# A change to a kernel

A Trainium2 kernel in Tile for eight cores. Each change is traced through the code before it is run; then its result is given, and at the end why.

## The inputs

From the reference program:

~~~python
D_MODEL = 1024
BATCH = 1
SEQ = 1024
DEPTH = 2
HEAD_DIM = 64
EPS = 1e-6
SWA_Q_HEADS = 8
SWA_KV_HEADS = 2
SWA_GROUP = SWA_Q_HEADS // SWA_KV_HEADS
WINDOW = 128
BLOCK = 128
SWA_WIDTH = SWA_Q_HEADS * HEAD_DIM
KV_WIDTH = SWA_KV_HEADS * HEAD_DIM
SSM_WIDTH = D_MODEL // 2
SSM_GROUP_CH = 16
SSM_GROUPS = SSM_WIDTH // SSM_GROUP_CH
SSM_STATE = 64
DT_MIN = 0.001
DT_MAX = 0.1
EVEN_IN = SWA_WIDTH + 2 * KV_WIDTH + SSM_WIDTH
EVEN_MIX = SWA_WIDTH + SSM_WIDTH
SB_HEADS = D_MODEL // HEAD_DIM
SB_WIDTH = SB_HEADS * HEAD_DIM
SB_BLOCK = 128
D_FF = -(-8 * D_MODEL // (3 * 256)) * 256
N_EVEN = (DEPTH + 1) // 2
N_ODD = DEPTH // 2
kernel_name = "hybrid_swa_s5_stickbreaking_trunk"
~~~

The reference program's inputs, by name, type and shape, before any split over the cores:

~~~text
x: bfloat16 [1, 1024, 1024]
even_norm: bfloat16 [1, 1024]
even_w_in: bfloat16 [1, 1024, 1280]
q_norm: bfloat16 [1, 64]
k_norm: bfloat16 [1, 64]
sinks: bfloat16 [1, 8]
ssm_a_re: bfloat16 [1, 32, 64]
ssm_a_im: bfloat16 [1, 32, 64]
ssm_b_re: bfloat16 [1, 32, 64, 16]
ssm_b_im: bfloat16 [1, 32, 64, 16]
ssm_c_re: bfloat16 [1, 32, 16, 64]
ssm_c_im: bfloat16 [1, 32, 16, 64]
ssm_d: bfloat16 [1, 512]
ssm_log_dt: bfloat16 [1, 32]
ssm_w_glu: bfloat16 [1, 512, 512]
ssm_b_glu: bfloat16 [1, 512]
even_w_out: bfloat16 [1, 1024, 1024]
odd_norm: bfloat16 [1, 1024]
odd_w_in: bfloat16 [1, 1024, 3072]
odd_w_out: bfloat16 [1, 1024, 1024]
ffn_norm: bfloat16 [2, 1024]
ffn_w_gate: bfloat16 [2, 1024, 2816]
ffn_w_up: bfloat16 [2, 1024, 2816]
ffn_w_down: bfloat16 [2, 2816, 1024]
~~~

## The kernel

This version passes the check below. Parts that the changes do not touch are left out, as marked.

~~~python
import concourse.bass as bass
import concourse.tile as tile
from concourse import mybir
from concourse.replica_groups import get_cc_xor_peer_info
F32, BF16, I32 = mybir.dt.float32, mybir.dt.bfloat16, mybir.dt.int32
AF = mybir.ActivationFunctionType
ALU = mybir.AluOpType
AX = mybir.AxisListType
ET = mybir.EngineType
GROUPS = [list(range(8))]
P = 128
D = 1024
KB = 8
DFF = 2816
EPS = 1e-6
TWO_PI = 6.283185
RND = 12582912.0
DBG = None
def input_shard_spec():
    c8 = ("core_a", "core_b", "hbm")
    return {
        "x": (None, c8, None),
# ... lines 23 to 32 left out
def kernel(tc, ins, outs):
    nc = tc.nc
    out = outs[0]
    V, S, G, T = nc.vector, nc.scalar, nc.gpsimd, nc.tensor
    def dbg(name, ap):
        if DBG is not None:
            DBG(nc, name, ap)
    with (
        tc.sbuf_pool(name="const", bufs=1) as const,
        tc.sbuf_pool(name="wgu", bufs=4) as wgu,
        tc.sbuf_pool(name="wdn", bufs=3) as wdn,
        tc.sbuf_pool(name="keep", bufs=1) as keep,
    ):
        psum = tc.psum_pool(name="ps", bufs=8)
        ps = psum.__enter__()
        pid = nc.sync.partition_id()
        def bank(name):
            return ps.tile([P, 512], F32, name=name, tag="b")
        def bank16(name):
            return ps.tile([P, 1024], BF16, name=name, tag="b")
        def warm_up(n, src):
            w = bank("warm")
            for _ in range(n):
                T.matmul(w[:, 0 : src.size() // P], lhsT=ident[:], rhs=src, start=True, stop=True)
        history = []
        def load(dst, src, after=()):
            d = nc.sync.dma_start(out=dst, in_=src)
            for x in (*history[-3:-2], *after):
                if x is not None:
                    tc.add_manual_dep(d.ins, x.ins.name, mybir.DependencyInfo(mybir.DependencyClass.Sync, mybir.DependencyReason.DATA))
            history.append(d)
        def ffn_tiles(l):
            wgv = ins["ffn_w_gate"][l].rearrange("(k p) n -> p k n", p=P)
            wuv = ins["ffn_w_up"][l].rearrange("(k p) n -> p k n", p=P)
            wdv = ins["ffn_w_down"][l].rearrange("(k p) n -> p k n", p=P)
            gu, dn, todo, late = [], [], [], []
            for j in range(6):
                w = 512 if j < 5 else 256
                t = wgu.tile([P, 2, KB, 512], BF16, name=f"gu{l}_{j}", tag="gu")
                for i, src in enumerate((wgv, wuv)):
                    for kh in range(2):
                        todo.append((t[:, i, 4 * kh : 4 * kh + 4, 0:w], src[:, 4 * kh : 4 * kh + 4, 512 * j : 512 * j + w]))
                gu.append(t)
                pool = wdn if l == 0 or j < 3 else wdx
                t = pool.tile([P, w // P, D], BF16, name=f"dn{l}_{j}", tag="dn" if l == 0 or j < 5 else "dn5", bufs=None if l == 0 or j < 3 else 2 if j < 5 else 1)
                late.append([(t[:, kh : kh + 2, :], wdv[:, 4 * j + kh : 4 * j + kh + 2, :]) for kh in range(0, w // P, 2)])
                dn.append(t)
                if j > 0:
                    todo += late.pop(0)
            return gu, dn, todo + late[0]
        ph1 = tc.sbuf_pool(name="ph1", bufs=1)
        p1 = ph1.__enter__()
        wg = p1.tile([P, 4, 512], BF16, name="wg")
        wo = p1.tile([P, 8, D], BF16, name="wo")
        gu0, dn0, todo0 = ffn_tiles(0)
        mix0 = tc.sbuf_pool(name="mix0", bufs=1)
        m0 = mix0.__enter__()
        f32t = lambda nm, shp, tag=None: m0.tile(shp, F32, name=nm, tag=tag or nm)
        b16t = lambda nm, shp, tag=None: m0.tile(shp, BF16, name=nm, tag=tag or nm)
        ur = b16t("ur", [P, 8, 64])
        vb = b16t("vb", [P, 8, 64])
        qr = b16t("qr", [P, 8, P])
        kr = b16t("kr", [P, 8, 256])
        nfq = f32t("nfq", [P, 8, 1])
        ysb = b16t("ysb", [P, 8, 64])
        osb = b16t("osb", [P, 8, 64])
        yr = keep.tile([P, 512], BF16, name="yr")
        orr = keep.tile([P, 512], BF16, name="orr")
        ro = keep.tile([P, 8, P], BF16, name="ro")
        xo = keep.tile([P, D], BF16, name="xo")
        prj = tc.sbuf_pool(name="prj", bufs=1)
        mp = prj.__enter__()
        win = mp.tile([P, KB, 1280], BF16, name="win")
        xh = mp.tile([P, KB, P], BF16, name="xh")
        xl = mp.tile([P, KB, P], BF16, name="xl")
        order = tc.manual_schedule(engines={ET.PE, ET.Activation, ET.DVE, ET.Pool, ET.SP})
        order.__enter__()
        bc = lambda ap, shape: ap.to_broadcast(shape)
        rows_a = b16t("rows_a", [P, P])
        c_in = b16t("c_in", [48, 4, 64])
        rows_g = b16t("rows_g", [8, P])
        d_in = b16t("d_in", [4, 16])
        dt_in = b16t("dt_in", [2, 2])
        b_re = b16t("b_re", [P, 2, 16])
        b_im = b16t("b_im", [P, 2, 16])
        gq = b16t("gq", [P, 64])
        gk = b16t("gk", [P, 64])
        snk = b16t("snk", [P, 1])
        rows_n = const.tile([24, P], BF16, name="rows_n")
# ... lines 122 to 127 left out
        dma = nc.sync.dma_start
        first = [
            lambda: dma(out=rows_a[32:34, :], in_=ins["ssm_a_re"][0].rearrange("(j g) n -> j (g n)", g=2)),
            lambda: dma(out=rows_a[64:66, :], in_=ins["ssm_a_im"][0].rearrange("(j g) n -> j (g n)", g=2)),
# ... lines 132 to 138 left out
        S.dma_start(out=rows_g[:], in_=ins["even_norm"][0].rearrange("(k p) -> k p", p=P))
        S.dma_start(out=dt_in[:], in_=ins["ssm_log_dt"][0].rearrange("(j g) -> j g", g=2))
        for k in range(KB):
            dma(out=win[:, k, :], in_=wv[:, k, :])
            if k < len(first):
                first[k]()
        dma(out=gq[:], in_=ins["q_norm"][:, :].to_broadcast([P, 64]))
        dma(out=gk[:], in_=ins["k_norm"][:, :].to_broadcast([P, 64]))
        for _ in range(2):
            load(*todo0.pop(0))
        dma(out=snk[:], in_=ins["sinks"][:, :].to_broadcast([P, 1]))
        dma(out=rows_n[0:16, :], in_=ins["ffn_norm"][:, :].rearrange("l (k p) -> (l k) p", p=P))
        dma(out=rows_n[16:24, :], in_=ins["odd_norm"][0].rearrange("(k p) -> k p", p=P))
        dma(out=bglu[:], in_=ins["ssm_b_glu"][:, :])
        ident = const.tile([P, P], BF16, name="ident")
        G.memset(ident[:], 1.0)
        G.affine_select(out=ident[:], in_=ident[:], pattern=[[-1, P]], compare_op=ALU.is_equal, fill=0.0, base=0, channel_multiplier=1)
        m05 = const.tile([P, 10], F32, name="m05")
        V.memset(m05[:], -0.5)
        halfpi = const.tile([P, 1], F32, name="halfpi")
        V.memset(halfpi[:], TWO_PI / 4)
        cnt_i = m0.tile([P, 145], I32, name="cnt_i")
# ... lines 161 to 164 left out
        G.tensor_copy(out=cnt[:], in_=cnt_i[:])
        mask = b16t("mask", [P, 2, 256])
        NEG = -1e30
        G.memset(mask[:], 0.0)
        G.memset(mask[:, 1, 0:P], NEG)
        G.affine_select(out=mask[:, 0, 0:P], in_=mask[:, 0, 0:P], pattern=[[1, P]], compare_op=ALU.is_gt, fill=NEG, base=0, channel_multiplier=-1)
# ... lines 171 to 177 left out
        V.memset(h[:], 0.0)
        def rsqrt(v, y, t, ss, scale, filler=()):
            filler = list(filler)
            def fill():
                if filler:
                    filler.pop(0)()
            V.tensor_scalar(out=v, in0=ss, scalar1=scale, scalar2=EPS, op0=ALU.mult, op1=ALU.add)
            fill()
            V.tensor_scalar(out=y.bitcast(I32), in0=v.bitcast(I32), scalar1=-0.5, scalar2=1597463007.0, op0=ALU.mult, op1=ALU.add)
# ... lines 187 to 194 left out
            for f in filler:
                f()
        def rpow(out, ss, n, count):
            G.tensor_scalar(out=out, in0=ss, scalar1=count * EPS, scalar2=None, op0=ALU.add)
            G.tensor_tensor(out=out, in0=out, in1=m05[:, 0:n], op=ALU.pow)
# ... lines 200 to 204 left out
        S.activation(xh[:].rearrange("p k t -> p (k t)"), xo[:], AF.Square, accum_out=ssx[:])
        rpow(rx[:], ssx[:], 1, D)
        G.tensor_scalar(out=rx[:], in0=rx[:], scalar1=32.0, scalar2=None, op0=ALU.mult)
        gp_, tpx = bank16("gp_"), bank16("tpx")
        gev = f32t("gev", [P, KB])
        still = wrev_r[:].rearrange("p a b c -> p (a b c)")
        warm_up(4, still)
        T.transpose(gp_[:, 0:8], rows_g[:], ident[0:8, 0:8])
        for k in range(KB):
            T.transpose(tpx[:, k * P : k * P + P], xo[:, k * P : k * P + P], ident[:])
        V.tensor_copy(out=rows_a[0:2, :].rearrange("j (g n) -> j g n", g=2), in_=bc(dt_in[:].unsqueeze(2), [2, 2, 64]))
        V.tensor_copy(out=gev[:], in_=gp_[:, 0:8])
        def x_split(hf, ks_):
            for k in ks_:
                V.scalar_tensor_tensor(out=xl[:, k, :], in0=tpx[:, k * P : k * P + P], scalar=gev[:, k : k + 1], in1=xh[:, k, :], op0=ALU.mult, op1=ALU.subtract)
        def x_high(hf):
            V.tensor_tensor(out=xh[:, 4 * hf : 4 * hf + 4, :], in0=tpx[:, 512 * hf : 512 * hf + 512].rearrange("p (k t) -> p k t", k=4), in1=bc(gev[:, 4 * hf : 4 * hf + 4].unsqueeze(2), [P, 4, P]), op=ALU.mult)
        pu_, pk_, pq_ = bank("pu_"), bank("pk_"), bank("pq_")
        def project(k):
            st, sp = k == 0, k == KB - 1
            if sp:
                T.matmul(pu_[:], lhsT=xh[:, k, :], rhs=win[:, k, 768:1280], start=st, stop=sp)
            T.matmul(pk_[:, 0:256], lhsT=xh[:, k, :], rhs=win[:, k, 512:768], start=st, stop=False)
            if sp:
                T.matmul(pk_[:, 0:P], lhsT=xl[:, k, :], rhs=win[:, k, 512:640], start=False, stop=sp)
            if not sp:
                T.matmul(pu_[:], lhsT=xh[:, k, :], rhs=win[:, k, 768:1280], start=st, stop=sp)
            T.matmul(pq_[:], lhsT=xh[:, k, :], rhs=win[:, k, 0:512], start=st, stop=False)
            if not sp:
                T.matmul(pk_[:, 0:P], lhsT=xl[:, k, :], rhs=win[:, k, 512:640], start=False, stop=sp)
            T.matmul(pq_[:], lhsT=xl[:, k, :], rhs=win[:, k, 0:512], start=False, stop=sp)
        warm_up(3, still)
        x_high(0)
        x_split(0, (0, 1, 2))
        x_high(1)
        V.tensor_copy(out=rows_a[96:100, :].rearrange("g (s p) -> g s p", s=8), in_=bc(d_in[:].unsqueeze(1), [4, 8, 16]))
        project(0)
        project(1)
        smp = bank16("smp")
        T.transpose(smp[:, 0:P], rows_a[:], ident[:])
        project(2)
        x_split(0, (3,))
        smv = f32t("smv", [P, P])
        V.tensor_copy(out=smv[:], in_=smp[:, 0:P])
# ... lines 249 to 252 left out
        NT_ = 145
# ... lines 254 to 256 left out
        V.tensor_tensor(out=den[:], in0=ar, in1=ar, op=ALU.mult)
        V.tensor_tensor(out=t2[:], in0=ai, in1=ai, op=ALU.mult)
        V.tensor_tensor(out=den[:], in0=den[:], in1=t2[:], op=ALU.add)
        V.tensor_tensor(out=ex[:], in0=ar, in1=dt_[:], op=ALU.mult)
        V.scalar_tensor_tensor(out=fr[:], in0=ai, scalar=0.15915494309189535, in1=dt_[:], op0=ALU.mult, op1=ALU.mult)
        for j in range(2):
            V.tensor_scalar(out=mgx[:, j, :], in0=cnt[:, 0:17], scalar1=ex[:, j : j + 1], scalar2=None, op0=ALU.mult)
        V.reciprocal(out=den[:], in_=den[:])
# ... lines 265 to 271 left out
        V.tensor_scalar(out=r1[:], in0=tt[:], scalar1=RND, scalar2=-RND, op0=ALU.add, op1=ALU.add)
        V.tensor_tensor(out=ca[:], in0=ar, in1=den[:], op=ALU.mult)
        V.tensor_tensor(out=cb[:], in0=ai, in1=den[:], op=ALU.mult)
        V.tensor_tensor(out=tt[:], in0=tt[:], in1=r1[:], op=ALU.subtract)
        x_split(1, (5,))
        V.tensor_scalar(out=r1[:], in0=tt[:], scalar1=0.25, scalar2=RND, op0=ALU.add, op1=ALU.add)
        V.scalar_tensor_tensor(out=r1[:], in0=r1[:], scalar=-RND, in1=tt[:], op0=ALU.add, op1=ALU.subtract)
# ... lines 279 to 291 left out
        V.tensor_copy(out=c_re[:], in_=cpv[:, :, 0:16])
        V.tensor_copy(out=c_im[:], in_=cpv[:, :, 32:48])
        lr, li = f32t("lr", [P, 2, 17]), f32t("li", [P, 2, 17])
        V.tensor_tensor(out=li[:], in0=mg[:], in1=sn[:, :, 0:17], op=ALU.mult)
        V.tensor_tensor(out=lr[:], in0=mg[:], in1=cs[:, :, 0:17], op=ALU.mult)
        m8 = f32t("m8", [P, 4, P])
        G.memset(m8[:, :, 0:1], 0.0)
        def cmul(nm, xr, xi, yr, yi, shp, eng, outr, outi, conj=None):
            a, b, c, d = [m0.tile(shp, F32, name=nm + e, tag=f"cm{e}_{shp[1]}_{eng is G}")[:] for e in "abcd"]
            step = lambda o, p, q, op: (lambda: eng.tensor_tensor(out=o, in0=p, in1=q, op=op))
            return [
                step(a, xr, yr, ALU.mult), step(b, xi, yi, ALU.mult), step(c, xr, yi if conj is None else conj, ALU.mult),
                step(outr, a, b, ALU.subtract), step(d, xi, yr, ALU.mult), step(outi, c, d, ALU.add if conj is None else ALU.subtract),
            ]
# ... lines 306 to 315 left out
        G.tensor_tensor(out=gqk[:], in0=gq[:], in1=gk[:], op=ALU.mult)
        G.tensor_scalar(out=gqk[:], in0=gqk[:], scalar1=0.125, scalar2=None, op0=ALU.mult)
        G.tensor_scalar(out=cni[:], in0=c_im[:], scalar1=-1.0, scalar2=None, op0=ALU.mult)
        V.tensor_scalar(out=lm1[:], in0=lr[:, :, 1], scalar1=-1.0, scalar2=None, op0=ALU.add)
# ... lines 320 to 360 left out
        S.copy(out=qs[:, :, 0, :], in_=pqv)
        for f in wrev[0][0:4]:
            f()
        V.tensor_reduce(out=sks[:], in_=sqk[:], axis=AX.X, op=ALU.add)
        rpow(fk[:], sks[:], 2, 64)
        G.tensor_scalar(out=fk[:], in0=fk[:], scalar1=rx[:], scalar2=8.0, op0=ALU.mult, op1=ALU.mult)
# ... lines 367 to 370 left out
        V.tensor_tensor(out=qs[:, :, 1, :], in0=pqv, in1=qs[:, :, 0, :], op=ALU.subtract)
# ... lines 372 to 374 left out
        V.tensor_copy(out=ks[:, :, 0], in_=kn2)
        m3[1][0]()
        V.tensor_tensor(out=ks[:, :, 1], in0=kn2, in1=ks[:, :, 0], op=ALU.subtract)
# ... lines 378 to 384 left out
        S.copy(out=uc[:], in_=ur[:].rearrange("p s (g q) -> p g s q", g=4))
# ... lines 386 to 390 left out
        V.tensor_copy(out=u[:].rearrange("p a b -> p (a b)"), in_=up[:, 0:512])
# ... lines 392 to 402 left out
        t, src = todo0[0]
# ... lines 404 to 406 left out
        V.tensor_reduce(out=sqs[:], in_=sq[:], axis=AX.X, op=ALU.add)
        S.copy(out=kts[:], in_=ktp[:, 0:512].rearrange("p (i a) -> p i a", i=2))
        V.tensor_copy(out=v2[:].rearrange("p a b -> p (a b)"), in_=v2p[:, 0:512])
# ... lines 410 to 440 left out
        for _ in range(3):
# ... lines 442 to 445 left out
        f32a = lambda nm, shp, tag=None: ma.tile(shp, F32, name=nm, tag=tag or nm)
        b16a = lambda nm, shp, tag=None: ma.tile(shp, BF16, name=nm, tag=tag or nm)
# ... lines 448 to 461 left out
        V.tensor_tensor(out=za[:], in0=xpv[:, 0], in1=ct, op=ALU.mult)
        V.tensor_tensor(out=zb[:], in0=xpv[:, 1], in1=st, op=ALU.mult)
        V.tensor_tensor(out=zc[:], in0=xpv[:, 1], in1=ct, op=ALU.mult)
        V.tensor_tensor(out=zd[:], in0=xpv[:, 0], in1=st, op=ALU.mult)
        V.tensor_tensor(out=z[:, 0], in0=za[:], in1=zb[:], op=ALU.add)
        V.tensor_tensor(out=z[:, 1], in0=zc[:], in1=zd[:], op=ALU.subtract)
        gs = f32a("gs", [P, 2, 2, P])
        V.tensor_tensor_scan(out=gs[:].rearrange("p a b c -> p (a b c)"), data0=m8[:].rearrange("p a c -> p (a c)"), data1=z[:].rearrange("p a b c -> p (a b c)"), initial=0.0, op0=ALU.mult, op1=ALU.add)
# ... lines 470 to 477 left out
        def scores(i):
            scs[i] = bank(f"sc{i}")
            for n in (2 * i, 2 * i + 1):
                o = scs[i][:, 256 * (n % 2) : 256 * (n % 2) + 256]
                T.matmul(o, lhsT=ident[:], rhs=mask[:, 1 if n == 0 else 0, :], start=True, stop=False)
                k0 = max(n - 1, 0)
                for e in range(2):
                    T.matmul(o[:, 256 - (n + 1 - k0) * P :], lhsT=qr[:, n, :], rhs=kr[:, k0 : n + 1, e * P : e * P + P], start=False, stop=(e == 1))
        def rowmax(i, steps=(0, 1)):
            m = mx[:, 2 * i : 2 * i + 2]
            if 0 in steps:
                V.reduce_max(out=m, in_=scs[i][:].rearrange("p (n k) -> p n k", n=2), axis=AX.X)
            if 1 not in steps:
                return
            V.tensor_tensor(out=m, in0=m, in1=nfq[:, 2 * i : 2 * i + 2, 0], op=ALU.mult)
            V.tensor_scalar(out=m, in0=m, scalar1=nsnk[:], scalar2=None, op0=ALU.min)
        def exps(i):
            for n in (2 * i, 2 * i + 1):
                S.activation(pr[:, n, :], scs[i][:, 256 * (n % 2) : 256 * (n % 2) + 256], AF.Exp, scale=fq[:, n : n + 1], bias=mx[:, n : n + 1], accum_out=rs[:, n : n + 1])
        def denom(hf):
            h4 = slice(4 * hf, 4 * hf + 4)
            V.scalar_tensor_tensor(out=rs[:, h4], in0=rs[:, h4], scalar=0.25, in1=es[:, h4], op0=ALU.mult, op1=ALU.add)
            V.reciprocal(out=rs[:, h4], in_=rs[:, h4])
        ptps, ptts, opp = {}, {}, {}
        def pflip(i):
            ptps[i] = bank16(f"ptp{i}")
            ptts[i] = b16a(f"pt{i}", [P, 4, P])
            for n2 in range(2):
                for b in range(2):
                    T.transpose(ptps[i][:, (2 * n2 + b) * P : (2 * n2 + b + 1) * P], pr[:, 2 * i + n2, b * P : b * P + P], ident[:])
        def pcopy(i, eng):
            eng(out=ptts[i][:].rearrange("p a b -> p (a b)"), in_=ptps[i][:, 0:512])
        def pv(i):
            if i % 2 == 0:
                opp[i // 2] = bank(f"op{i // 2}")
            for n in (2 * i, 2 * i + 1):
                o = opp[i // 2][:, (n % 4) * 64 : (n % 4) * 64 + 64]
                if n > 0:
                    T.matmul(o, lhsT=ptts[i][:, 2 * (n % 2), :], rhs=vb[:, n - 1, :], start=True, stop=False)
                T.matmul(o, lhsT=ptts[i][:, 2 * (n % 2) + 1, :], rhs=vb[:, n, :], start=(n == 0), stop=True)
        def oout(hf):
            h4 = slice(4 * hf, 4 * hf + 4)
            return V.tensor_tensor(out=osb[:, h4, :], in0=opp[hf][:, 0:256].rearrange("p (n d) -> p n d", n=4), in1=bc(rs[:, h4].unsqueeze(2), [P, 4, 64]), op=ALU.mult)
        warm_up(6, u[:].rearrange("p a b -> p (a b)"))
        scores(0)
        V.tensor_tensor(out=za[:], in0=gs[:, 0], in1=ct, op=ALU.mult)
        G.tensor_tensor(out=zc[:], in0=gs[:, 1], in1=ct, op=ALU.mult)
        G.tensor_scalar(out=snk4[:], in0=snk[:], scalar1=-1.3862943611198906, scalar2=None, op0=ALU.add)
        G.tensor_scalar(out=nsnk[:], in0=snk[:], scalar1=-1.0, scalar2=None, op0=ALU.mult)
        G.tensor_scalar(out=fq[:], in0=nfq[:, :, 0], scalar1=-1.0, scalar2=None, op0=ALU.mult)
        V.tensor_tensor(out=zb[:], in0=gs[:, 1], in1=st, op=ALU.mult)
        V.tensor_tensor(out=zd[:], in0=gs[:, 0], in1=st, op=ALU.mult)
        V.tensor_tensor(out=h[:, 0, :, 1 : P + 1], in0=za[:], in1=zb[:], op=ALU.subtract)
        V.tensor_tensor(out=h[:, 1, :, 1 : P + 1], in0=zc[:], in1=zd[:], op=ALU.add)
# ... lines 532 to 534 left out
        for j in range(2):
            for g2 in range(2):
                T.matmul(yp[g2][:, j * P : j * P + P], lhsT=u[:, 2 * j + g2, :], rhs=m1[:, 2 * j + g2, :], start=True, stop=False)
                T.matmul(yp[g2][:, j * P : j * P + P], lhsT=u[:, 2 * j + g2, :], rhs=dmat[:, 2 * j + g2, :], start=False, stop=False)
            if j == 0:
                warm_up(5, u[:].rearrange("p a b -> p (a b)"))
            for ri, m in enumerate((m3r, m3i)):
                for g2 in range(2):
                    r0 = 64 * g2
                    T.matmul(yp[g2][:, j * P : j * P + P], lhsT=h[r0 : r0 + 64, ri, j, 0:P], rhs=m[r0 : r0 + 64, j, :, :].rearrange("p t q -> p (t q)"), start=False, stop=(ri == 1))
        scores(2)
        scores(3)
        rowmax(1, (0,))
        y2, yt = f32a("y2", [P, 2, 256]), f32a("yt", [P, 2, 256])
        for g2 in range(2):
            S.activation(y2[:, g2, :], yp[g2][:, 0:256], AF.Square, scale=0.044715**0.5)
        for g2 in range(2):
            if g2 == 0:
                exps(0)
            V.scalar_tensor_tensor(out=y2[:, g2, :], in0=y2[:, g2, :], scalar=1.0, in1=yp[g2][:, 0:256], op0=ALU.add, op1=ALU.mult)
        rowmax(1, (1,))
        S.activation(yt[:], y2[:], AF.Tanh, scale=0.7978845608028654)
        exps(1)
        S.activation(es[:, 0:4], mx[:, 0:4], AF.Exp, bias=snk4[:])
        rowmax(2, (0,))
        pflip(0)
        warm_up(2, wo[:, 4, 0:512])
        for g2 in range(2):
            for j in range(2):
                gate_y = V.scalar_tensor_tensor(out=ysb[:, :, 32 * j + 16 * g2 : 32 * j + 16 * g2 + 16], in0=yt[:, g2, P * j : P * j + P].rearrange("p (t q) -> p t q", t=8), scalar=1.0, in1=yp[g2][:, P * j : P * j + P].rearrange("p (t q) -> p t q", t=8), op0=ALU.add, op1=ALU.mult)
        rowmax(2, (1,))
        exps(2)
        cc1 = tc.collective(replica_groups=GROUPS, shared_outs=[yr[:], orr[:]], sems=2)
        cc = cc1.__enter__()
        inc = cc.remote_dma_broadcast_einops(yr[:].rearrange("p (r f) -> p r f", r=8), ysb[:], remote_sem=cc.sems[0], rearrange="R (S c) s f -> S (c s) R f", sizes={"c": 16, "s": 8})
        cc.wait_inc(cc.sems[0], inc, acquire=[yr[:]])
        rnp = bank16("rnp")
        T.transpose(rnp[:, 0:24], rows_n[:], ident[0:24, 0:24])
        rowmax(3)
        exps(3)
        S.activation(es[:, 4:8], mx[:, 4:8], AF.Exp, bias=snk4[:])
        gn = const.tile([P, 24], F32, name="gn")
        S.copy(out=gn[:], in_=rnp[:, 0:24])
        g_ffn, g_odd = [gn[:, 0:8], gn[:, 8:16]], gn[:, 16:24]
        pcopy(0, V.tensor_copy)
        def flip4(nm, src, first=S.copy):
            tp = bank16(nm + "p")
            dst = p1.tile([P, 4, P], BF16, name=nm)
            for k in range(4):
                T.transpose(tp[:, k * P : k * P + P], src[:, k * P : k * P + P], ident[:])
            first(out=dst[:, 0:2].rearrange("p a b -> p (a b)"), in_=tp[:, 0:256])
            V.tensor_copy(out=dst[:, 2:4].rearrange("p a b -> p (a b)"), in_=tp[:, 256:512])
            return dst
        pflip(1)
        gp = bank("gp")
        T.matmul(gp[:], lhsT=ones1[:], rhs=bglu[:], start=True, stop=False)
        warm_up(1, wo[:, 4, 0:512])
        pcopy(1, V.tensor_copy)
        pflip(2)
        yT = flip4("yT", yr, V.tensor_copy)
        warm_up(2, wo[:, 4, 0:512])
        pcopy(2, V.tensor_copy)
        denom(0)
        pv(0)
        pv(1)
        warm_up(2, wo[:, 4, 0:512])
        pflip(3)
        pcopy(3, S.copy)
        oout(0)
        for k in range(4):
            T.matmul(gp[:], lhsT=yT[:, k, :], rhs=wg[:, k, :], start=False, stop=(k == 3))
        pv(2)
        pv(3)
        denom(1)
        gate_o = oout(1)
        inc = cc.remote_dma_broadcast_einops(orr[:].rearrange("p (r f) -> p r f", r=8), osb[:], remote_sem=cc.sems[1], rearrange="R p S f -> S p R f")
        cc.wait_inc(cc.sems[1], inc, acquire=[orr[:]])
        cc1.__exit__(None, None, None)
        dbg("ysb", ysb[:])
        dbg("osb", osb[:])
        for t in halves:
            load(*t, after=[gate_y])
        for t in todo0:
            load(*t, after=[gate_o])
        th = p1.tile([P, 512], BF16, name="th")
        yg = p1.tile([P, 512], BF16, name="yg")
        for hf in range(2):
            c = slice(256 * hf, 256 * hf + 256)
            S.activation(th[:, c], gp[:, c], AF.Tanh, scale=0.25)
            V.scalar_tensor_tensor(out=yg[:, c], in0=th[:, c], scalar=1.0, in1=yr[:, c], op0=ALU.add, op1=ALU.mult)
        warm_up(2, wo[:, 4, 0:512])
        ygT = flip4("ygT", yg)
        xp1 = [bank(f"xp1{hf}") for hf in range(2)]
        for k in range(4):
            if k == 2:
                oT = flip4("oT", orr)
            for hf in range(2):
                T.matmul(xp1[hf][:], lhsT=ygT[:, k, :], rhs=wo[:, 4 + k, hf * 512 : hf * 512 + 512], start=(k == 0), stop=False)
        for hf in range(2):
            for k in range(4):
                T.matmul(xp1[hf][:], lhsT=oT[:, k, :], rhs=wo[:, k, hf * 512 : hf * 512 + 512], start=False, stop=(k == 3))
        x1 = keep.tile([P, D], F32, name="x1", tag="xa")
        x1b = keep.tile([P, D], BF16, name="x1b", tag="xb")
        for hf in range(2):
            V.scalar_tensor_tensor(out=x1b[:, hf * 512 : hf * 512 + 512], in0=xp1[hf][:], scalar=0.25, in1=xo[:, hf * 512 : hf * 512 + 512], op0=ALU.mult, op1=ALU.add)
        order.__exit__(None, None, None)
        att.__exit__(None, None, None)
        mix0.__exit__(None, None, None)
        ph1.__exit__(None, None, None)
        wdx_ = tc.sbuf_pool(name="wdx", bufs=3)
        wdx = wdx_.__enter__()
        ph2 = tc.sbuf_pool(name="ph2", bufs=1)
        p2 = ph2.__enter__()
        wo1 = p2.tile([P, 8, D], BF16, name="wo1")
        wq = p2.tile([P, KB, 384], BF16, name="wq")
        wqv = ins["odd_w_in"][0].rearrange("(k p) n -> p k n", p=P)
        wo1v = ins["odd_w_out"][0].rearrange("(r p) n -> p r n", p=P)
        for i in range(3):
            load(wq[:, :, i * P : i * P + P], wqv[:, :, bass.ds(i * D + pid * P, P)], after=history[-2:-1] if i == 0 else ())
        KS = (1, 1, 2, 2, 2)
        cols0 = [(0, 512), (512, 896), (896, 1024)]
        def norm_t(pool, nm, xr, gain):
            hn = pool.tile([P, D], BF16, name=nm + "hn")
            s1 = pool.tile([P, 4], F32, name=nm + "s1")
            for i, (a, e) in enumerate(cols0):
                S.activation(hn[:, a:e], xr[:, a:e], AF.Square, accum_out=s1[:, i : i + 1])
            V.tensor_scalar(out=s1[:, 3:4], in0=s1[:, 0:1], scalar1=s1[:, 1:2], scalar2=D * EPS, op0=ALU.add, op1=ALU.add)
            r = pool.tile([P, 1], F32, name=nm + "r")
            G.tensor_tensor(out=r[:], in0=s1[:, 3:4], in1=s1[:, 2:3], op=ALU.add)
            G.tensor_tensor(out=r[:], in0=r[:], in1=m05[:, 0:1], op=ALU.pow)
            S.activation(warm1[:], s1[:, 2:3], AF.Sigmoid)
            ht = [pool.tile([P, n, P], BF16, name=nm + f"ht{i}") for i, n in enumerate(KS)]
            tps = [bank16(nm + f"tp{i}") for i in range(len(KS))]
            def normalise(i):
                k0, n = sum(KS[:i]), KS[i]
                V.tensor_scalar(out=hn[:, k0 * P : (k0 + n) * P], in0=xr[:, k0 * P : (k0 + n) * P], scalar1=r[:], scalar2=32.0, op0=ALU.mult, op1=ALU.mult)
                for k in range(n):
                    T.transpose(tps[i][:, k * P : k * P + P], hn[:, (k0 + k) * P : (k0 + k + 1) * P], ident[:])
            def gain_(i):
                k0, n = sum(KS[:i]), KS[i]
                V.tensor_tensor(out=ht[i][:], in0=tps[i][:, 0 : n * P].rearrange("p (k t) -> p k t", k=n), in1=bc(gain[:, k0 : k0 + n].unsqueeze(2), [P, n, P]), op=ALU.mult)
            with tc.manual_schedule(engines={ET.PE, ET.DVE}):
                warm_up(10, x1b[:, 0:512])
                normalise(0)
                normalise(1)
                warm_up(2, x1b[:, 0:512])
                for i in range(2, len(KS)):
                    gain_(i - 2)
                    normalise(i)
                    warm_up(1, x1b[:, 0:512])
                gain_(len(KS) - 2)
                gain_(len(KS) - 1)
            return ht
        def ffn(l, xb, gu, dn, cols, finish, residual):
            with tc.sbuf_pool(name=f"ffn{l}", bufs=2) as fp:
                ht = []
                with tc.manual_schedule(engines={ET.PE, ET.Activation, ET.DVE}):
                    for i in range(2):
                        tp = bank16(f"xt{l}_{i}")
                        t = fp.tile([P, 4, P], BF16, name=f"ht{l}_{i}")
                        for k in range(4):
                            T.transpose(tp[:, k * P : k * P + P], xb[:, (4 * i + k) * P : (4 * i + k + 1) * P], ident[:])
                        for k in range(2):
                            S.activation(t[:, k, :], tp[:, k * P : k * P + P], AF.Copy, scale=g_ffn[l][:, 4 * i + k : 4 * i + k + 1])
                        V.tensor_tensor(out=t[:, 2:4, :], in0=tp[:, 256:512].rearrange("p (k t) -> p k t", k=2), in1=g_ffn[l][:, 4 * i + 2 : 4 * i + 4].unsqueeze(2).to_broadcast([P, 2, P]), op=ALU.mult)
                        ht.append(t)
                    jk = fp.tile([P, D], BF16, name=f"jk{l}")
                    rr = fp.tile([P, 1], F32, name=f"rr{l}")
                    S.activation(jk[:], xb[:], AF.Square, accum_out=rr[:])
                    residual()
                rpow(rr[:], rr[:], 1, D)
                G.tensor_scalar(out=rr[:], in0=rr[:], scalar1=32.0, scalar2=None, op0=ALU.mult)
                acc = [bank(f"acc{l}_{i}") for i in range(3)]
                hh, hT = {}, {}
                def up(j, between):
                    w = 512 if j < 5 else 256
                    pg, pu = bank(f"pg{l}_{j}"), bank(f"pu{l}_{j}")
                    for i, pp in enumerate((pg, pu)):
                        for k in range(KB):
                            T.matmul(pp[:, 0:w], lhsT=ht[k // 4][:, k % 4, :], rhs=gu[j][:, i, k, 0:w], start=(k == 0), stop=(k == KB - 1))
                        if i == 0 and between is not None:
                            flip(between)
                    sg = fp.tile([P, 512], F32, name=f"sg{l}_{j}", tag="sg")
                    S.activation(sg[:, 0:w], pg[:, 0:w], AF.Silu, scale=rr[:])
                    hh[j] = fp.tile([P, 512], BF16, name=f"hh{l}_{j}", tag="hh")
                    V.scalar_tensor_tensor(out=hh[j][:, 0:w], in0=pu[:, 0:w], scalar=rr[:], in1=sg[:, 0:w], op0=ALU.mult, op1=ALU.mult)
                def flip(j):
                    w = 512 if j < 5 else 256
                    tp = bank16(f"ft{l}_{j}")
                    for k in range(w // P):
                        T.transpose(tp[:, k * P : k * P + P], hh[j][:, k * P : k * P + P], ident[:])
                    hT[j] = fp.tile([P, 4, P], BF16, name=f"hT{l}_{j}", tag="hT" if l == 0 else f"hT{j}", bufs=3 if l == 0 else 1)
                    V.tensor_copy(out=hT[j][:, 0 : w // P, :].rearrange("p a b -> p (a b)"), in_=tp[:, 0:w])
                def down(j, which, ks=None):
                    w = 512 if j < 5 else 256
                    for k in ks or range(w // P):
                        for i in which:
                            a, e = cols[i]
                            T.matmul(acc[i][:, 0 : e - a], lhsT=hT[j][:, k, :], rhs=dn[j][:, k, a:e], start=(j == 0 and k == 0), stop=(j == 5 and k == w // P - 1))
                with tc.manual_schedule(engines={ET.PE}):
                    early = (0, 1, 2) if l == 0 else (0,)
                    for j in range(6):
                        up(j, j - 1 if j else None)
                        if 1 < j:
                            down(j - 2, early)
                    flip(5)
                    down(4, early[:2])
                    for i in range(3):
                        for j in range(0 if i not in early else 4 if i == 2 else 5, 6):
                            down(j, (i,))
                        finish(i, acc[i])
        x2 = keep.tile([P, D], F32, name="x2")
        def fin0(i, acc):
            a, e = cols0[i]
            V.tensor_tensor(out=x2[:, a:e], in0=acc[:, 0 : e - a], in1=x1[:, a:e], op=ALU.add)
        def x1_full():
            for hf in range(2):
                V.scalar_tensor_tensor(out=x1[:, hf * 512 : hf * 512 + 512], in0=xp1[hf][:], scalar=0.25, in1=xo[:, hf * 512 : hf * 512 + 512], op0=ALU.mult, op1=ALU.add)
        ffn(0, x1b, gu0, dn0, cols0, fin0, x1_full)
        dbg("x2", x2[:])
        mix1 = tc.sbuf_pool(name="mix1", bufs=1)
        m1_ = mix1.__enter__()
        causal = m1_.tile([P, P], BF16, name="causal")
        G.memset(causal[:], 0.0)
        G.affine_select(out=causal[:], in_=causal[:], pattern=[[-1, P]], compare_op=ALU.is_gt, fill=NEG, base=0, channel_multiplier=1)
        zero = m1_.tile([P, 1], BF16, name="zero")
        G.memset(zero[:], 0.0)
        mixs = tc.sbuf_pool(name="mixs", bufs=3)
        ms = mixs.__enter__()
        mixh = tc.sbuf_pool(name="mixh", bufs=1)
        mh = mixh.__enter__()
        warm1 = m1_.tile([P, 1], F32, name="warm1")
        ht = norm_t(mh, "no", x2, g_odd)
        H = [mh.tile([P, 8, n, P], BF16, name=f"H{i}") for i, n in enumerate(KS)]
        Hk = [H[i][:, :, k, :] for i, n in enumerate(KS) for k in range(n)]
        cc2 = tc.collective(replica_groups=GROUPS, shared_outs=[*(h[:] for h in H), ro[:]], sems=6)
        cc = cc2.__enter__()
        for i in range(len(KS)):
            inc = cc.remote_dma_broadcast_einops(H[i][:], ht[i][:], remote_sem=cc.sems[i], repeat="R p k t -> S p R k t")
            cc.wait_inc(cc.sems[i], inc, acquire=[H[i][:]])
        trig = cc.last_trigger
        gu1, dn1, todo1 = ffn_tiles(1)
        for i in range(4):
            load(wo1[:, 2 * i : 2 * i + 2, :], wo1v[:, 2 * i : 2 * i + 2, :], after=[trig])
        for t in todo1[:16]:
            load(*t)
        qT = m1_.tile([P, 1024], BF16, name="qT")
        kT = m1_.tile([P, 1024], BF16, name="kT")
        vv = m1_.tile([P, 8, P], BF16, name="vv")
# ... lines 784 to 786 left out
        late_ = pz.tile([P, 1024], F32, name="pqk1", tag="zp")
        pp = [[pz.tile([P, 512], F32, name=f"pqk0{i}", tag="po"), late_[:, 512 * i : 512 * i + 512]] for i in range(2)]
        with tc.manual_schedule(engines={ET.PE, ET.Activation, ET.DVE}):
            for k in range(KB):
                hk = Hk[k]
                for hf in range(2):
                    for i in range(2):
                        T.matmul(pp[i][hf][:], lhsT=wq[:, k, i * P : i * P + P], rhs=hk[:, 4 * hf : 4 * hf + 4, :], start=(k == 0), stop=(k == KB - 1))
            for hf in range(2):
                S.copy(out=qT[:, 512 * hf : 512 * hf + 512], in_=pp[0][hf][:])
                V.tensor_copy(out=kT[:, 512 * hf : 512 * hf + 512], in_=pp[1][hf][:])
        so = m1_.tile([P, 8, P], BF16, name="so")
        cum = [ms.tile([P, 1025], F32, name=f"cum{i}", tag=f"cum{i}", bufs=1) for i in range(4)]
# ... lines 800 to 803 left out
        def logits(i):
            qb, h_ = items[i]
            r0, n = 64 * h_, (qb + 1) * P
            zp = pz.tile([P, 1024], F32, name=f"zp{i}", tag="zp")
            for a in range(0, n, 512):
                e = min(a + 512, n)
                T.matmul(zp[:, a:e], lhsT=qT[r0 : r0 + 64, qb * P : n], rhs=kT[r0 : r0 + 64, a:e], start=True, stop=(e < n))
            T.matmul(zp[:, n - P : n], lhsT=ident[:], rhs=causal[:], start=False, stop=True)
            sg[i] = ms.tile([P, 1024], F32, name=f"sg{i}", tag="sg", bufs=3)
            S.activation(sg[i][:, 0:n], zp[:, 0:n], AF.Sigmoid, scale=-0.125)
        def scan(i):
            n = (items[i][0] + 1) * P
            c = cum[i % 4]
            V.tensor_tensor_scan(out=c[:, 1024 - n : 1024][:, ::-1], data0=sg[i][:, 0:n][:, ::-1], data1=zero[:].to_broadcast([P, n]), initial=1.0, op0=ALU.mult, op1=ALU.add)
            if i < 6:
                wt[i] = ms.tile([P, n], BF16, name=f"wt{i}", bufs=1)
            else:
                wt[i] = mw.tile([P, 1024], BF16, name=f"wt{i}", tag="wt", bufs=4)
            E = V if i >= 13 else G
            E.tensor_tensor(out=wt[i][:, 0:n], in0=c[:, 1025 - n : 1025], in1=c[:, 1024 - n : 1024], op=ALU.subtract)
        def turn(i):
            n = (items[i][0] + 1) * P
            tp = pz.tile([P, 1024], BF16, name=f"tp{i}", tag="tp")
            for _ in range(4 if i < 10 else 0):
                T.transpose(tp[:, 0:P], qT[:, 0:P], ident[:])
            for a in range(0, n, P):
                T.transpose(tp[:, a : a + P], wt[i][:, a : a + P], ident[:])
            wT[i] = mw.tile([P, 1024], BF16, name=f"wT{i}", tag="wT")
            (V.tensor_copy if i in (13, 15) else S.copy)(out=wT[i][:, 0:n], in_=tp[:, 0:n])
        def values(i):
            qb, h_ = items[i]
            r0 = 64 * h_
            if h_ == 0:
                po[qb] = pz.tile([P, 512], F32, name=f"po{qb}", tag="po")
            for kb in range(qb + 1):
                T.matmul(po[qb][r0 : r0 + 64, 0:P], lhsT=vv[:, kb, r0 : r0 + 64], rhs=wT[i][:, kb * P : kb * P + P], start=(kb == 0), stop=(kb == qb))
            if h_ == 1:
                S.copy(out=so[:, qb, :], in_=po[qb][:, 0:P])
        pvv = [pz.tile([P, 512], F32, name=f"pvv{hf}", tag="tp") for hf in range(2)]
        def keep_warm(n):
            for _ in range(n):
                T.matmul(pvv[0][:], lhsT=ident[:], rhs=qT[:, 0:512], start=True, stop=True)
        def project_v(units):
            for u in units:
                k, hf = u // 2, u % 2
                for r in range(4 * hf, 4 * hf + 4):
                    T.matmul(pvv[hf][:, (r % 4) * P : (r % 4) * P + P], lhsT=Hk[k][:, r, :], rhs=wq[:, k, 2 * P : 3 * P], start=(k == 0 and r % 4 == 0), stop=(k == KB - 1 and r % 4 == 3))
        NI = len(items)
        with tc.manual_schedule(engines={ET.PE, ET.Activation, ET.DVE, ET.Pool}):
            keep_warm(1)
            logits(0)
# ... lines 855 to 868 left out
                    mw = mixw.__enter__()
                if s_ == 6:
                    V.tensor_copy(out=vv[:, 4:8, :].rearrange("p a b -> p (a b)"), in_=pvv[1][:])
                for i in turned.get(s_, ()):
                    turn(i)
                for i in turned.get(s_ - 1, ()):
                    values(i)
        dbg("so", so[:])
        psz.__exit__(None, None, None)
        psum = tc.psum_pool(name="ps2", bufs=8)
        ps = psum.__enter__()
        inc = cc.remote_dma_broadcast_einops(ro[:], so[:], remote_sem=cc.sems[5], rearrange="R p S f -> S p R f")
        cc.wait_inc(cc.sems[5], inc, acquire=[ro[:]])
        trig = cc.last_trigger
        cc2.__exit__(None, None, None)
        for t in todo1[16:]:
            load(*t, after=[trig])
        S.activation(warm1[:], so[:, 0, 0:1], AF.Silu)
        order = tc.manual_schedule(engines={ET.PE, ET.DVE})
        order.__enter__()
        warm_up(5, wo1[:, 0, 0:512])
        mixw.__exit__(None, None, None)
        mixs.__exit__(None, None, None)
        mix1.__exit__(None, None, None)
        x3b = keep.tile([P, D], BF16, name="x3b", tag="xb")
        x3 = keep.tile([P, D], F32, name="x3", tag="xa")
        xp3 = [bank(f"xp3_{hf}") for hf in range(2)]
        for hf in range(2):
            for r in range(8):
                T.matmul(xp3[hf][:], lhsT=ro[:, r, :], rhs=wo1[:, r, hf * 512 : hf * 512 + 512], start=(r == 0), stop=(r == 7))
        for hf in range(2):
            V.tensor_tensor(out=x3b[:, hf * 512 : hf * 512 + 512], in0=xp3[hf][:], in1=x2[:, hf * 512 : hf * 512 + 512], op=ALU.add)
        order.__exit__(None, None, None)
        def x3_full():
            for hf in range(2):
                V.tensor_tensor(out=x3[:, hf * 512 : hf * 512 + 512], in0=xp3[hf][:], in1=x2[:, hf * 512 : hf * 512 + 512], op=ALU.add)
            dbg("x3", x3[:])
        ph2.__exit__(None, None, None)
        cols1 = [(0, 384), (384, 768), (768, 1024)]
        with tc.sbuf_pool(name="fin", bufs=1) as fin:
            ya = [fin.tile([P, 8, e - a], BF16, name=f"ya{i}") for i, (a, e) in enumerate(cols1)]
            cc = tc.collective(replica_groups=GROUPS, shared_outs=[t[:] for t in ya], sems=3)
            tcc = cc.__enter__()
            def fin1(i, acc):
                a, e = cols1[i]
                V.tensor_tensor(out=ya[i][:, 0, :], in0=acc[:, 0 : e - a], in1=x3[:, a:e], op=ALU.add)
                for arm in tc.SwitchCoreId([ET.Pool, ET.SP], n=128):
                    r = arm.logical % 8
                    if r:
                        to = get_cc_xor_peer_info(arm.logical, r)
                        tcc.remote_dma(ya[i][:, r, :], ya[i][:, 0, :], remote_sem=tcc.sems[i], pid=to.peer_pid, routing_id=to.peer_routing_id, dma_engine_mask=to.peer_dma_mask)
                    else:
                        if i == 0:
                            tcc.wait_entry_barrier(synchronizes=[t[:] for t in ya])
                        inc = 0
                        for q in range(1, 8):
                            inc += get_cc_xor_peer_info(arm.logical + q, q).peer_dma_mask.bit_count()
                        tcc.wait_inc(tcc.sems[i], inc, acquire=[ya[i][:]])
                        nc.sync.dma_start(out=out[0].rearrange("(r p) d -> p r d", p=P)[:, :, a:e], in_=ya[i][:])
            ffn(1, x3b, gu1, dn1, cols1, fin1, x3_full)
            cc.__exit__(None, None, None)
        wdx_.__exit__(None, None, None)
        psum.__exit__(None, None, None)
~~~

## The check

Each version is built for the chip and then run in the instruction-level simulator with its race detector on. The run must end, and the outputs must be finite and agree with the reference within bounds. A version can fail by a data race, a semaphore race, a deadlock, NaN or inf, wrong values, a read of memory that it has not written, or a refusal by the build. The simulator fills memory that was never written with NaN and refuses most reads of bytes that still belong to an earlier tile. Tile gives a tile its slot at its first write; tiles of one tag take their slots in the order in which the code first writes them, while other ready work may be reordered; a deadlock over slots is found when the kernel is built.

## Change 1, to the kernel above

~~~diff
--- before.py
+++ after.py
@@ -625,18 +625,32 @@
         warm_up(2, wo[:, 4, 0:512])
         ygT = flip4("ygT", yg)
         xp1 = [bank(f"xp1{hf}") for hf in range(2)]
-        for k in range(4):
-            if k == 2:
-                oT = flip4("oT", orr)
-            for hf in range(2):
-                T.matmul(xp1[hf][:], lhsT=ygT[:, k, :], rhs=wo[:, 4 + k, hf * 512 : hf * 512 + 512], start=(k == 0), stop=False)
-        for hf in range(2):
-            for k in range(4):
-                T.matmul(xp1[hf][:], lhsT=oT[:, k, :], rhs=wo[:, k, hf * 512 : hf * 512 + 512], start=False, stop=(k == 3))
+        def mixed(hf, w, ks_, src):
+            for k in ks_:
+                T.matmul(xp1[hf][:], lhsT=src[:, k, :], rhs=wo[:, w + k, hf * 512 : hf * 512 + 512], start=(w + k == 4), stop=(w + k == 3))
         x1 = keep.tile([P, D], F32, name="x1", tag="xa")
         x1b = keep.tile([P, D], BF16, name="x1b", tag="xb")
-        for hf in range(2):
+        def x1_half(hf):
             V.scalar_tensor_tensor(out=x1b[:, hf * 512 : hf * 512 + 512], in0=xp1[hf][:], scalar=0.25, in1=xo[:, hf * 512 : hf * 512 + 512], op0=ALU.mult, op1=ALU.add)
+        def turned_tokens(l, i, xb):
+            tp = bank16(f"xt{l}_{i}")
+            t = keep.tile([P, 4, P], BF16, name=f"xT{l}_{i}", tag=f"xT{i}")
+            for k in range(4):
+                T.transpose(tp[:, k * P : k * P + P], xb[:, (4 * i + k) * P : (4 * i + k + 1) * P], ident[:])
+            for k in range(2):
+                S.activation(t[:, k, :], tp[:, k * P : k * P + P], AF.Copy, scale=g_ffn[l][:, 4 * i + k : 4 * i + k + 1])
+            V.tensor_tensor(out=t[:, 2:4, :], in0=tp[:, 256:512].rearrange("p (k t) -> p k t", k=2), in1=g_ffn[l][:, 4 * i + 2 : 4 * i + 4].unsqueeze(2).to_broadcast([P, 2, P]), op=ALU.mult)
+            return t
+        mixed(0, 4, range(4), ygT)
+        oT = flip4("oT", orr)
+        mixed(1, 4, range(2), ygT)
+        mixed(0, 0, range(4), oT)
+        x1_half(0)
+        mixed(1, 4, range(2, 4), ygT)
+        mixed(1, 0, range(1), oT)
+        xT0 = turned_tokens(0, 0, x1b)
+        mixed(1, 0, range(1, 4), oT)
+        x1_half(1)
         order.__exit__(None, None, None)
         att.__exit__(None, None, None)
         mix0.__exit__(None, None, None)
@@ -652,6 +666,7 @@
         for i in range(3):
             load(wq[:, :, i * P : i * P + P], wqv[:, :, bass.ds(i * D + pid * P, P)], after=history[-2:-1] if i == 0 else ())
         KS = (1, 1, 2, 2, 2)
+        SPLIT = (1, 3)
         cols0 = [(0, 512), (512, 896), (896, 1024)]
         def norm_t(pool, nm, xr, gain):
             hn = pool.tile([P, D], BF16, name=nm + "hn")
@@ -685,33 +700,27 @@
                 gain_(len(KS) - 2)
                 gain_(len(KS) - 1)
             return ht
-        def ffn(l, xb, gu, dn, cols, finish, residual):
+        def ffn(l, xb, first, gu, dn, cols, finish, residual):
             with tc.sbuf_pool(name=f"ffn{l}", bufs=2) as fp:
-                ht = []
-                with tc.manual_schedule(engines={ET.PE, ET.Activation, ET.DVE}):
-                    for i in range(2):
-                        tp = bank16(f"xt{l}_{i}")
-                        t = fp.tile([P, 4, P], BF16, name=f"ht{l}_{i}")
-                        for k in range(4):
-                            T.transpose(tp[:, k * P : k * P + P], xb[:, (4 * i + k) * P : (4 * i + k + 1) * P], ident[:])
-                        for k in range(2):
-                            S.activation(t[:, k, :], tp[:, k * P : k * P + P], AF.Copy, scale=g_ffn[l][:, 4 * i + k : 4 * i + k + 1])
-                        V.tensor_tensor(out=t[:, 2:4, :], in0=tp[:, 256:512].rearrange("p (k t) -> p k t", k=2), in1=g_ffn[l][:, 4 * i + 2 : 4 * i + 4].unsqueeze(2).to_broadcast([P, 2, P]), op=ALU.mult)
-                        ht.append(t)
+                ht = [first]
+                rr = fp.tile([P, 1], F32, name=f"rr{l}")
+                def second_half():
+                    ht.append(turned_tokens(l, 1, xb))
                     jk = fp.tile([P, D], BF16, name=f"jk{l}")
-                    rr = fp.tile([P, 1], F32, name=f"rr{l}")
                     S.activation(jk[:], xb[:], AF.Square, accum_out=rr[:])
                     residual()
-                rpow(rr[:], rr[:], 1, D)
-                G.tensor_scalar(out=rr[:], in0=rr[:], scalar1=32.0, scalar2=None, op0=ALU.mult)
+                    rpow(rr[:], rr[:], 1, D)
+                    G.tensor_scalar(out=rr[:], in0=rr[:], scalar1=32.0, scalar2=None, op0=ALU.mult)
                 acc = [bank(f"acc{l}_{i}") for i in range(3)]
                 hh, hT = {}, {}
                 def up(j, between):
                     w = 512 if j < 5 else 256
                     pg, pu = bank(f"pg{l}_{j}"), bank(f"pu{l}_{j}")
-                    for i, pp in enumerate((pg, pu)):
-                        for k in range(KB):
-                            T.matmul(pp[:, 0:w], lhsT=ht[k // 4][:, k % 4, :], rhs=gu[j][:, i, k, 0:w], start=(k == 0), stop=(k == KB - 1))
+                    for i, k0, k1 in ((0, 0, 4), (1, 0, 4), (0, 4, 8), (1, 4, 8)) if j == 0 else ((0, 0, 8), (1, 0, 8)):
+                        for k in range(k0, k1):
+                            T.matmul((pg, pu)[i][:, 0:w], lhsT=ht[k // 4][:, k % 4, :], rhs=gu[j][:, i, k, 0:w], start=(k == 0), stop=(k == KB - 1))
+                            if j == 0 and i == 0 and k == SPLIT[l]:
+                                second_half()
                         if i == 0 and between is not None:
                             flip(between)
                     sg = fp.tile([P, 512], F32, name=f"sg{l}_{j}", tag="sg")
@@ -750,7 +759,7 @@
         def x1_full():
             for hf in range(2):
                 V.scalar_tensor_tensor(out=x1[:, hf * 512 : hf * 512 + 512], in0=xp1[hf][:], scalar=0.25, in1=xo[:, hf * 512 : hf * 512 + 512], op0=ALU.mult, op1=ALU.add)
-        ffn(0, x1b, gu0, dn0, cols0, fin0, x1_full)
+        ffn(0, x1b, xT0, gu0, dn0, cols0, fin0, x1_full)
         dbg("x2", x2[:])
         mix1 = tc.sbuf_pool(name="mix1", bufs=1)
         m1_ = mix1.__enter__()
@@ -884,7 +893,7 @@
         for t in todo1[16:]:
             load(*t, after=[trig])
         S.activation(warm1[:], so[:, 0, 0:1], AF.Silu)
-        order = tc.manual_schedule(engines={ET.PE, ET.DVE})
+        order = tc.manual_schedule(engines={ET.PE, ET.DVE, ET.Activation})
         order.__enter__()
         warm_up(5, wo1[:, 0, 0:512])
         mixw.__exit__(None, None, None)
@@ -896,7 +905,8 @@
         for hf in range(2):
             for r in range(8):
                 T.matmul(xp3[hf][:], lhsT=ro[:, r, :], rhs=wo1[:, r, hf * 512 : hf * 512 + 512], start=(r == 0), stop=(r == 7))
-        for hf in range(2):
+                if hf and r == 3:
+                    xT1 = turned_tokens(1, 0, x3b)
             V.tensor_tensor(out=x3b[:, hf * 512 : hf * 512 + 512], in0=xp3[hf][:], in1=x2[:, hf * 512 : hf * 512 + 512], op=ALU.add)
         order.__exit__(None, None, None)
         def x3_full():
@@ -925,7 +935,7 @@
                             inc += get_cc_xor_peer_info(arm.logical + q, q).peer_dma_mask.bit_count()
                         tcc.wait_inc(tcc.sems[i], inc, acquire=[ya[i][:]])
                         nc.sync.dma_start(out=out[0].rearrange("(r p) d -> p r d", p=P)[:, :, a:e], in_=ya[i][:])
-            ffn(1, x3b, gu1, dn1, cols1, fin1, x3_full)
+            ffn(1, x3b, xT1, gu1, dn1, cols1, fin1, x3_full)
             cc.__exit__(None, None, None)
         wdx_.__exit__(None, None, None)
         psum.__exit__(None, None, None)
~~~

### Trace

1. The diff, hunk by hunk.
 - Output projection: the loops over `xp1` become `mixed(hf, w, ks_, src)`, `x1_half(hf)` and `turned_tokens(l, i, xb)`. `turned_tokens` takes a PSUM bank `xt{l}_{i}` (tag "b") and a `keep` tile `xT{l}_{i}` under tag `xT0` or `xT1`.
 - `SPLIT = (1, 3)` is added.
 - `ffn` gains `first`; the second half of the transposed tokens, `jk`, the residual and `rr` move into `second_half()`, called inside `up(0)`. The j = 0 matmuls run in four pieces.
 - Call sites pass `xT0` and `xT1`.
 - The order before `x3b` gains `ET.Activation`; `xT1` is made inside the `xp3` loop at `hf == 1, r == 3`.

2. Flags of `mixed`. Start is `w + k == 4`: for w=4 this is k=0; for w=0 it would be k=4, never reached. Stop is `w + k == 3`: w=0, k=3; w=4 gives at least 4, never. Bank `xp1[0]`: ygT 0..3 (start at k=0), then oT 0..3 (stop at 3). Bank `xp1[1]`: ygT 0,1, ygT 2,3, oT 0, oT 1..3. Each bank gets eight matmuls, one start, one stop, and weights `wo[4+k]` with ygT and `wo[k]` with oT, as before. Between pieces of `xp1[1]` other banks are written; those have their own tiles, so no start clears its bits.

3. Is `x1_half(0)` a read of `xp1[0]` after its stop? Yes, in program order after `mixed(0, 0, range(4), oT)`. It writes columns 0..511 of `x1b`. `turned_tokens(0, 0, x1b)` reads columns (0+k)*128, k=0..3, so 0..511: written. `g_ffn[0]` is `gn[:, 0:8]`, written by `S.copy` much earlier. Columns 512..1023 arrive with `x1_half(1)`, before `second_half`.

4. PSUM slots around this point. The pool has eight banks. Before `xp1`: `gp`, flips and warm banks, released after their last accessor. New order of first writes: warm, `ygTp`, `xp1[0]`, `oTp`, `xp1[1]`, `xt0_0`. Is `xp1[1]` created before `oTp` but first written after it a trouble? Slots follow first writes, and `oTp` is freed by its two copies, which need only `orr`. `xp1[0]`, `xp1[1]` and `xt0_0` hold three at the end, and the older banks have readers earlier in the ordered queues. No cycle arises.

5. Does `order` cover Activation here? It was opened with PE, Activation, DVE, Pool, SP. In program order on Activation: oT's first copy, then xT0's two activations. On DVE: oT's second copy, `x1_half(0)`, the xT0 multiply, `x1_half(1)`. PE: the transposes for xT0 wait for `x1_half(0)`, which waits for the earlier `mixed(0,...)`. All point backwards.

6. `keep` space. Tags `xT0` and `xT1` each hold [128, 4, 128] BF16 = 1024 bytes per partition, 2 KiB in all, kept for the kernel. The `fp` pool sheds `ht{l}_0` and `ht{l}_1` with bufs=2: 2 tiles × 2 × 1024 = 4 KiB while `ffn` is live. But in the mix phases the growth is 2 KiB. Could the mixer phases be full? Of printed tiles in phase 1: `wgu` 4×16384 = 64 KiB, `wdn` 3×8192 = 24 KiB, `wg` 4 KiB, `wo` 16 KiB, and in `keep` yr, orr 1 KiB each, ro, xo, x1b 2 KiB each, x1, x2 4 KiB each. `win` is 20 KiB. That sums to about 145 KiB, with m0 on top and partly left out; the total cannot be formed.

7. The second mixer in the same way: `wgu` 64 KiB, `wdn` 24, `wdx` with tag "dn" bufs 2 = 16 KiB and "dn5" at 4 KiB, `wo1` 16, `wq` 6, `keep` 16 plus 2 new, giving about 148. In `mix1`: `qT`, `kT`, `vv`, `so` 2 KiB each, then in `mixs` `cum` 4×4100 ≈ 16, `sg` 3×4 = 12, `wt0..5`. `mh` holds H of 8×8×128×2 = 16 KiB, plus hn and ht of 2 KiB each. Together about 205 or less, with `wt0..5` sizes dependent on left-out `items`, and `mixw` apparently opened after `mh` closes.

8. That figure deserves bytes, since the limit is about 208 KiB. 65536+24576 = 90112; `wdx` 20480 makes 110592; `wo1` 16384 and `wq` 6144 make 133120; `keep`: yr 1024, orr 1024, ro 2048, xo 2048, xa 4096, xb 2048, x2 4096 = 16384, making 149504; new 2048 gives 151552; `mix1` 8192 plus causal 256 and small = about 160100; `cum` 16400 and `sg` 12288 give about 188800; `mh` about 20480 gives 209300. The limit of 208 KiB is 212992. That leaves about 3.6 KiB, before `const` (`ident` 256, `gn` 96, others) and `wt0..5` (at least 256 each, 1536). If items went large first, `wt` would be up to 2 KiB each and the passing code would already overflow. So small ones come first; for qb 0,0,1,1,2,2 `wt` needs 256+256+512+512+768+768 = 3072. The remainder is then near zero with 2048 added. Exact `const`, padding and the order of `items` are not printed, so this is a real open risk rather than a shown overflow.

9. Tag reuse: `xT{l}_0` shares tag `xT0`, bufs=1. `xT1_0` is first written in the xp3 phase; `xT0_0`'s last readers are the ffn 0 `up(5)` matmuls, long before. `xT1_1` likewise follows `xT0_1`. Releases precede in every queue.

10. `second_half()` inside `up`. For l=0 the SPLIT is 1: within the (0, 0, 4) piece after k=1. `ht` then becomes length 2 before k=4 is used. It is called once, because i=0 visits k=1 once; for l=1, k=3 once. `ht[k // 4]` for k=4..7 is read only afterwards.

11. The four pieces at j=0: pg k 0..3 (start k=0), pu 0..3, pg 4..7 (stop k=7), pu 4..7. Separate banks, so interleaving is clean. `between` is None at j=0, so `flip` is not called twice.

12. Is `rr` written before use? `rr` is created earlier; the Square writes it, `rpow` rewrites it in `second_half`, and `Silu` reads it after the loop. `residual()` for l=0 reads `xp1` and writes `x1`. `finish` reads `x1` later.

13. PSUM during ffn 0. First writes: pg0, [xt0_1], pu0, pg1 and so on. `xp1[0..1]` free after `x1_full` on DVE. At the start: `xp1` two, xt0_0, pg0, xt0_1, pu0 = 6, within eight. The `acc` banks are first written at `down(0)` in j=2. The manual order covers PE only, while Activation and DVE are now free. Their work depends on work written earlier in the code, so no wait runs backwards.

14. The ffn 1 side. `turned_tokens(1, 0, x3b)` sits in the loop at hf=1, r=3; `x3b` half 0 is written by the `V.tensor_tensor` now at the end of the hf=0 iteration, before it. Indentation: the loop header for the second loop is removed, so the add belongs to `for hf`. Half 0 is written after its eight matmuls, then hf=1 r=0..3, then transposes of columns 0..511. `xp3[1]` continues in its own bank. Banks: warm, xp3 two, xt1_0.

15. Activation in that order now: the only ordered Activation work is xT1's two copies, which read `xt1_0` and `gn`. `S.activation(warm1...)` precedes the order. `mixs` and `mix1` exit inside, but their readers precede. `x3b` under tag "xb" waits for `x1b`'s readers, which are xT0's transposes and those in ffn 0 and `norm_t`'s warm-ups.

16. Legality: activation PSUM to SBUF BF16 with a [P,1] F32 scale; the transposes are bf16 into a bf16 bank as before; `rpow` stays on Pool with SBUF operands. `turned_tokens` looks up `ps` by closure through `bank16`, and `ps` is rebound to "ps2" before the `xp3` loop, as `bank16` already relies on.

17. Weighing. Accumulation flags, first writes, slots and bank use all close. The riskiest new access is xT0's transposes of `x1b[:, 0:512]`, closed by `x1_half(0)` just above. What stays open is 2 KiB of longer-lived `keep` space, in a second mixer whose estimated total is close to the limit. The forecast is a pass, with a build refusal for space as the main alternative.

Verdict before the run: it passes the check (chance of passing: 77 in 100).

### Result

The version was refused by the build.

~~~text
ValueError: Not enough space for pool "mixh" with 20.0625 kb per partition, max_allocated=0 in MemoryType.SB. There was 18.21875 kb per partition left
Pool allocated at kernel.py:774
~~~

## Trying a fix

Step 8 names this fault: `mixh` needs 20.0625 KiB and finds 18.21875, short by 1.84375, against the 2 KiB that tags `xT0` and `xT1` add to `keep`. The repair must return nearly all 2 KiB; `yr` and `orr`, equally large and already consumed, can lend their slots.

~~~diff
--- before.py
+++ after.py
@@ -97,6 +97,6 @@
         ysb = b16t("ysb", [P, 8, 64])
         osb = b16t("osb", [P, 8, 64])
-        yr = keep.tile([P, 512], BF16, name="yr")
-        orr = keep.tile([P, 512], BF16, name="orr")
+        yr = keep.tile([P, 512], BF16, name="yr", tag="xT0")
+        orr = keep.tile([P, 512], BF16, name="orr", tag="xT1")
         ro = keep.tile([P, 8, P], BF16, name="ro")
         xo = keep.tile([P, D], BF16, name="xo")
~~~

Both tags stay at 1 KiB, so `keep` returns to its old size and `mixh` finds 20.21875 KiB. `xT0_0` follows the reads of `yr` for `yg`, and `xT0_1` follows the transposes of `orr`; both buffers were acquired before those reads. The new risk is reuse of buffers from `shared_outs`, but `cc1` has closed and its counts cover the peers' writes. A fault hidden behind the allocation remains possible, though steps 2, 9 and 13 hold. Chance of passing: 86 in 100.

The patched version passed the check.

The run confirms that the token tiles fit in the slots of `yr` and `orr`, and that no race or deadlock lay behind the refusal; the patched version was not run on a chip. The patch cures the fault for the check. It keeps every part of the change, because the printed readers of both old tiles already come before the new first writes.

## Why change 1 failed

The deciding rule is in the message: a pool must fit in what the open pools leave. A tile in `keep` is charged for the whole kernel, and tiles that share a tag share its slots, which is Tile's rule. Before the change the transposed tokens lived in `fp`, closed before `mixh` opens, so the second mixer never paid for them.

On a chip. The build refuses this version, so no program exists and nothing reaches a chip.

The trace in hindsight. Steps 6 to 8 found the right place: 2 KiB of longer-lived `keep` space in a nearly full second mixer. Step 8 then called it an open risk and step 17 forecast a pass. Step 7's "about 205 or less" was too low as a total: step 8's own bytes give about 204.4 KiB before `const` and `wt0..5`, and about 207.4 KiB with `wt0..5`.

Step 8 was right to charge `wt0..5` beside `mixh`, since `ms.tile` takes them from `mixs`, which is open below it. Its count fell short in another way: it named `const` but subtracted nothing for it before calling the remainder near zero. In `const`, `rows_n` and `ident` at 256 bytes each, `gn` at 96 and `m05` at 40 are printed. These 648 bytes already exceed the roughly 620 that step 8's own figures leave (212992 − 209300 − 3072). Step 8 also took 208 KiB as the limit, a figure that the Trainium skill (SBUF) gives only approximately, so the printed lines could not fix the exact margin.

Step 6 rightly said that the 4 KiB shed by `fp` counts only while `ffn` is live and that the mix phases grow by 2 KiB. With an estimate this tight, a build refusal deserved far more weight. The patched version passed with only the tags of `yr` and `orr` changed, so apart from space the trace's forecast of a pass held.

To carry over. When a change moves a tile from a short-lived pool to one open for the whole kernel, charge its bytes to the fullest phase, not to the phase that uses it, and look for a finished tile of at least the same size whose tag it can share.
